# A change to a kernel

A Trainium2 kernel in raw Bass. Each change is traced through the code before it is run; then its result is given, and at the end why.

## The inputs

From the reference program:

~~~python
D_MODEL = 1024
BATCH = 1
SEQ = 512
DEPTH = 2
N_MIXERS = 4
HEAD_DIM = 64
N_HEADS = D_MODEL // HEAD_DIM
SWA_KV_HEADS = 4
SWA_WINDOW = 128
SWA_BLOCK = 128
NSA_KV_GROUPS = 2
NSA_CMP_LEN = 32
NSA_CMP_STRIDE = 16
NSA_SEL_LEN = 64
NSA_TOPK = 8
NSA_WINDOW = 512
NSA_QBLOCK = 64
NSA_FORCE_BONUS = 1.0e4
GLA_HEADS = 4
GLA_DK = D_MODEL // 2
GLA_DV = D_MODEL
GLA_GATE_RANK = 16
GLA_TAU = 16.0
GLA_CHUNK = 64
POOL_WINDOWS = (2, 4, 8, 16)
POOL_GROUP = D_MODEL // 4
MEM_LEN = 256
XATTN_HEADS = 4
FFN_DIM = 2816
DN_ALPHA = (2 * DEPTH) ** 0.25
DN_BETA = (8 * DEPTH) ** -0.25
LN_EPS = 1e-5
NEG_INF = -1e30
SWA_IN = N_HEADS * HEAD_DIM + 2 * SWA_KV_HEADS * HEAD_DIM
NSA_IN = N_HEADS * HEAD_DIM + 6 * NSA_KV_GROUPS * HEAD_DIM + 3 * N_HEADS
GLA_IN = 2 * GLA_DK + 2 * GLA_DV + GLA_GATE_RANK
kernel_name = 'hybrid_interleaved_deepnorm_macaron_block'
~~~

The reference program's inputs, by name, type and shape:

~~~text
x: float32 [1, 512, 1024]
mem: float32 [1, 256, 1024]
ln_g: float32 [2, 4, 1024]
ln_b: float32 [2, 4, 1024]
ffn1_w_gate: float32 [2, 1024, 2816]
ffn1_w_up: float32 [2, 1024, 2816]
ffn1_w_down: float32 [2, 2816, 1024]
ffn2_w_gate: float32 [2, 1024, 2816]
ffn2_w_up: float32 [2, 1024, 2816]
ffn2_w_down: float32 [2, 2816, 1024]
xattn_w_q: float32 [2, 1024, 1024]
xattn_w_kv: float32 [2, 1024, 2048]
xattn_w_o: float32 [2, 1024, 1024]
swa_w_in: float32 [1, 1024, 1536]
swa_sinks: float32 [1, 16]
swa_w_out: float32 [1, 1024, 1024]
nsa_w_in: float32 [1, 1024, 1840]
nsa_cmp_pos: float32 [1, 2, 32, 64]
nsa_cmp_w1: float32 [1, 2, 32, 64, 64]
nsa_cmp_w2: float32 [1, 2, 64, 64]
nsa_w_out: float32 [1, 1024, 1024]
gla_w_in: float32 [0, 1024, 3088]
gla_w_gate2: float32 [0, 16, 512]
gla_b_gate: float32 [0, 512]
gla_norm_g: float32 [0, 256]
gla_w_out: float32 [0, 1024, 1024]
pool_w: float32 [0, 4, 256, 256]
pool_scale: float32 [0, 1024]
~~~

## The kernel

This version passes the check below. Parts that the changes do not touch are left out, as marked.

~~~python
from contextlib import ExitStack
import numpy as np
import concourse.bass as bass
from concourse import mybir
ALU = mybir.AluOpType
ACT = mybir.ActivationFunctionType
AX = mybir.AxisListType
F32 = mybir.dt.float32
F32R = mybir.dt.float32r
I32 = mybir.dt.int32
P = 128
D = 1024
KC = D // P
SEQ = 512
NT = SEQ // P
MEM = 256
DEPTH = 2
HEADS = 16
FFN = 2816
FPARTS = (8, 7, 7)
NPAIR = sum(FPARTS)
NCMP = SEQ // 16 - 1
EPS = 1e-5
ALPHA = (2 * DEPTH) ** 0.25
MASKED = -1.0e34
# ... lines 26 to 32 stand in the diff
X_PARTS = (0, 1, 2, 4, 6, 8)
LAST = (3, 4, 5, 6, 7)
FILL = {0: ((0, 0, 1), (0, 1, 1), (0, 2, 2), (0, 4, 2), (0, 6, 1)),
        1: ((0, 7, 1), (0, 8, 2), (0, 10, 2), (0, 12, 2), (0, 14, 2)),
        2: ((1, 0, 1), (1, 1, 1), (1, 2, 1)),
        3: ((1, 3, 1), (1, 4, 1)),
        4: ((1, 5, 1), (1, 6, 1)),
        5: ((1, 8, 2), (1, 10, 2), (1, 12, 2), (1, 14, 2), (1, 7, 1))}
FILL_BEHIND = {1: (1, 3), 3: (3,), 4: (3,), 5: (1, 4)}
X_BANK = {0: (6, 4), 1: (6, 4), 4: (6, 5), 5: (6, 4)}
FILL_BANK = (5, 7)
MEMORY = {0: 1, 1: 2, 3: 3, 4: 4, 5: 5}
TOKENS = {"swa": {0: 1, 1: 2, 2: 3}, "nsa": {1: 2, 3: 3}}
OUT_BANK = (7, 6, 5)
UP_BANK = (2, 3, 4, 5)
FIRST_BANK = (2, 3, 4)
S_BANK = (4, 5, 6)
T_BANK = {"swa": (2, 3), "nsa": (2, 3, 1), "x": (2, 3)}
O_BANK = {"swa": (0,), "nsa": (0,), "x": (0, 1)}
SEEN = {"swa": ((3, 2, 1, 0),), "nsa": ((3, 2), (1, 0))}
TURNS = 6
Q_BANK = {"swa": (1, 7), "nsa": (7, 7)}
NSA_TOKENS = 2 * P + 3 * HEADS
NSA_Q = (-10, -7, -6, -4, -3, -2, -1, 1)
WITHIN = {"swa": (-1, 0, 1, 2, 4, 6), "nsa": (-10, -7, -6, -3, 7, 10, 13)}
SWA_Q = (-4, -4, -3, -2, 0, 0, 1, 2)
B_MEAN, B_RSTD, B_SHIFT, B_VAR = 0, 1, 2, 3
def head_pairs(kind):
    if kind == "swa":
        return [(i, i + 4) if e == 0 else (8 + i, 12 + i) for i in range(4) for e in range(2)]
    return [(c, c + 8) for c in range(8)]
def slope(head):
    return float(2.0 ** (-8.0 * (head + 1) / HEADS))
class Stage:
    def __init__(self, kind, layer, ln):
        self.kind, self.layer, self.ln = kind, layer, ln
        self.up, self.out, self.fill = [], [], []
# ... lines 70 to 81 left out
class Group:
    def __init__(self, count, n, pair, part, first, gate, up, base):
        self.count, self.n, self.pair, self.part, self.first = count, n, pair, part, first
        self.gate, self.up, self.base = gate, up, base
        self.i = pair - max(first, WHOLE)
# ... lines 87 to 90 left out
class Mixer:
    def __init__(self, kind):
# ... lines 93 to 97 left out
        for p in range(8):
            self.base.append(len(self.units))
            first = len(self.values)
            for br in (("swa",) if kind == "swa" else ("sel", "cmp", "win")):
# ... lines 102 to 111 left out
                for j in (3, 2, 1, 0):
                    need = n0 + 7 - 2 * j
                    whole = len(self.queries(j)) <= 2
                    for parts in ([[(0, j), (1, j)]] if whole else [[(0, j)], [(1, j)]]):
                        late = parts[0][0] if j == 0 and not whole else 0
# ... lines 117 to 121 left out
            self.values[first:] = sorted(self.values[first:], key=lambda v: v[-1].at)
# ... lines 123 to 128 left out
        self.after = [v[-1].at + behind for v in self.values]
# ... lines 130 to 176 left out
def plan():
# ... lines 178 to 182 left out
    for ln in range(NLN):
        layer, which = divmod(ln, 4)
        kind = ("ffn", ("swa", "nsa")[layer % 2], "x", "ffn")[which]
        st = Stage(kind, layer, ln)
        st.fill0 = fills
        if kind == "ffn":
            st.s0, st.g0, st.p0, st.groups = len(sizes), count, NPAIR * len([s for s in stages if s.kind == "ffn"]), []
            for part, nf in enumerate(FPARTS):
                st.up.append([(slab(), slab()) for _ in range(nf)])
                st.out.append([slab(nf) for _ in range(KC)])
                h0 = sum(FPARTS[:part])
                mine = [Group(count + p - max(h0, WHOLE), count - st.g0 + p - max(h0, WHOLE), p, part, h0,
                              *st.up[part][p - h0], st.s0 % SLOTS) for p in range(max(h0, WHOLE), h0 + nf)]
# ... lines 196 to 211 left out
def build(nc, io):
# ... lines 213 to 215 left out
    with ExitStack() as ctx:
# ... lines 217 to 221 left out
        x_hi = sb("x_hi", [P, KC, SEQ], F32R)
        x_lo = sb("x_lo", [P, KC, SEQ], F32R)
# ... lines 224 to 248 left out
        gated = [f2[:, 512 * i:512 * (i + 1)] for i in range(2)]
        hidden = [f2[:, 1024 + 512 * i:1536 + 512 * i] for i in range(2)]
# ... lines 251 to 274 left out
        comb = {1: (x_hi[:, 0:4, half[1]], x_lo[:, 0:4, half[1]]), 2: (rows4[0], rows4[1]), 3: (rows4[2], rows4[3]),
# ... lines 276 to 300 left out
        bank = [ctx.enter_context(nc.psum_tensor(f"bank{i}", [P, 512], F32)) for i in range(8)]
# ... lines 302 to 305 left out
        slab_done = sem("slab_done")
# ... lines 307 to 353 left out
        diff_ready, comb_hi, comb_lo = sem("diff_ready"), sem("comb_hi"), sem("comb_lo")
        of_pairs = {k: sem(k) for k in ("gated", "hidden", "hhi", "hlo")}
        for st in stages:
            if st.kind == "ffn":
                names = ()
            elif st.kind == "x":
                names = ("qhi", "qlo", "s", "nm", "p", "rinv", "pn", "t", "hi", "lo", "pv", "ohi", "olo")
            else:
                names = ("sink",) * (st.kind == "swa") + ("khi", "klo", "vhi", "vlo", "qhi", "qlo", "s", "add", "p", "rinv", "pn", "t", "ta", "td",
                         "pv", "ohi", "olo", "chain")
                if st.kind == "nsa":
                    names += ("stk", "stk2", "c1", "bsb", "hsum", "gelu", "c2", "chi", "clo", "gexp", "gate",
                              "zero", "post", "gated")
# ... lines 367 to 375 left out
        for st in ffns:
            for g in sum(st.groups, []):
                grouped[g.gate], grouped[g.up] = g, g
            for part in st.out:
                for j, s in enumerate(part):
                    turned_slot[s] = (st.s0 + j) % SLOTS
        def slot(s):
            return turned_slot.get(s, s % SLOTS)
        def plain(s):
            return s + 1 - len([x for x in grouped if x <= s])
        def same_slot(s):
            return max((x for x in range(s) if x not in grouped and slot(x) == slot(s)), default=None)
        def wait_lo(engine, s):
# ... lines 389 to 391 left out
            else:
                engine.wait_ge(lo_ready, plain(s) - before)
# ... lines 394 to 410 left out
        def by_token(st, b, i=None):
# ... lines 412 to 446 left out
        def _(sp):
            rows = {7: 0, 8: 0}
            for s, n in enumerate(sizes):
                if s >= RAW and s - RAW in grouped:
                    g = grouped[s - RAW]
                    if s - RAW == g.gate:
# ... lines 453 to 470 left out
        def _(pool):
            at = [0]
            def feed(upto):
                while at[0] <= min(upto, total - 1):
# ... lines 475 to 478 left out
                    pool.wait_ge(hi_ready, plain(s))
# ... lines 480 to 508 left out
            def base(st, j):
                pool.tensor_tensor(t[:, j, :], x_hi[:, j, :].bitcast(F32), x_lo[:, j, :].bitcast(F32),
                                   ALU.add).then_inc(base_in, 1)
            def ffn(st):
                feed(st.up[0][WHOLE - 1][1])
# ... lines 514 to 520 left out
            def out_bases(st, scratch, count, load=None):
                first = st.out[0][0]
                feed(first + 2)
                pool.wait_ge(scratch, count)
                for j in range(KC):
                    base(st, j)
                    if j == 2 or j >= 4:
                        feed(first + max(j, 3))
# ... lines 529 to 534 left out
            def mixer(st):
                z, M = st.sem, mixers[st.kind]
                order = kv_order(st.kind)
                if st.kind == "nsa":
                    pool.wait_ge(slab_done, plain(st.slab[order[0]] - 1))
# ... lines 540 to 557 left out
                for n in range(M.n + 1):
# ... lines 559 to 567 left out
                    if u.br == "cmp":
                        pool.tensor_tensor(r8.rearrange("p (a b h) -> p a b h", a=2, b=2),
                                           q8.rearrange("p (a b h) -> p a b h", a=2, b=2),
                                           gates[:, :, 2 * u.p:2 * u.p + 2].rearrange("p (b a) h -> p a b h", a=2),
                                           ALU.mult).then_inc(z["gated"], 1)
                        pool.wait_ge(z["gated"], u.p + 1)
# ... lines 574 to 600 left out
            def norm(st):
                first = (st.fill[-1][2] if st.fill else st.out[-1])[-1] + 1
                for j in range(KC):
                    if j == 0:
                        feed(first + (2 if len(st.fill) < 3 else 1))
                    elif j == 1:
                        feed(first + 2)
                    elif j == 6:
                        feed(first + 3)
                    pool.wait_ge(x_full, kept(stages[st.ln + 1], j))
                    pool.tensor_tensor(x_lo[:, j, :], t[:, j, :], x_hi[:, j, :].bitcast(F32),
# ... lines 612 to 628 left out
        def _(act):
            at = [0]
            def feed(upto):
                while at[0] <= min(upto, total - 1):
# ... lines 633 to 637 left out
                    if same_slot(s) is not None:
                        act.wait_ge(slab_done, plain(same_slot(s)))
# ... lines 640 to 658 left out
            for k in range(KC):
                act.wait_ge(x_in[(0, 1, 2, 2, 3, 3, 4, 4)[k]], 16)
                act.activation(x_hi[:, k, :], t[:, k, :], ACT.Copy).then_inc(xhi_ready, 1)
                if k == 0:
                    feed(0)
            feed(1)
            act.dma_start(lng[:], io["ln_g"]).then_inc(consts_in, 16)
            act.dma_start(lnb[:], io["ln_b"]).then_inc(consts_in, 16)
            act.dma_start(sinks[:], io["sinks"]).then_inc(consts_in, 16)
            act.dma_start(cw2[:], io["cmp_w2"]).then_inc(consts_in, 16)
            def memory_in():
                act.dma_start(mem_raw, io["mem"]).then_inc(mem_in, 16)
            def memory_round(n):
                act.wait_ge(mem_in, 16 * n)
                act.activation(mem_hi, mem_raw, ACT.Copy).then_inc(mem_hi_ready, 1)
            def ffn(st):
                z = st.sem
                def gate(pair):
                    act.wait_ge(slab_done, plain(st.up[0][pair][0]))
                    if pair >= 2:
                        act.wait_ge(z["hidden"], st.p0 + pair - 1)
                    act.activation(gated[pair % 2], bank[UP_BANK[2 * pair % 4]][:], ACT.Silu).then_inc(z["gated"], 1)
                def hi(pair, first):
                    act.wait_ge(z["hidden"], st.p0 + pair + 1)
                    act.activation(h_hi[:, pair - first, :], hidden[pair % 2], ACT.Copy).then_inc(z["hhi"], 1)
                def comb_round(i, order):
                    act.wait_ge(diff_ready, 4 * ffns.index(st) + order + 1)
                    act.activation(comb[i][0], diff[i - 1], ACT.Copy).then_inc(comb_hi, 1)
                def gate_round(g):
                    landed(act, g.gate)
                    if g.i:
                        act.wait_ge(m2, g.count)
# ... lines 691 to 704 stand in the diff
                    landed(act, g.up)
                    if g.i >= 2:
                        act.wait_ge(m4, g.count - 1)
                    else:
                        act.wait_ge(slab_done, plain(st.out[g.part - 1][7] if g.part else st.s0 + 3))
                    act.activation(w_up(g)[0], raw_half(g.up, 1), ACT.Copy).then_inc(up_hi, 1)
                def keep1(g):
                    act.wait_ge(m1, g.count + 1)
                    act.activation(snaps(g, 0), bank_a(g)[:, 0:256], ACT.Copy).then_inc(snap1, 1)
                def keep2(g):
                    act.wait_ge(m6, g.count + 1)
                    act.activation(snaps(g, 1), bank_a(g)[:, 0:256], ACT.Copy).then_inc(snap2, 1)
                def keep3(g):
                    act.wait_ge(m5, g.count + 1)
                    act.activation(snaps(g, 2), bank_a(g)[:, 0:256], ACT.Copy).then_inc(snap3, 1)
                def silu_first(g):
                    act.wait_ge(first_out, g.count + 1)
                    own = gated[g.pair % 2][:, half[0]]
                    act.activation(own, own, ACT.Silu)
                def silu_second(g):
                    act.wait_ge(m3, g.count + 1)
                    act.wait_ge(z["hidden"], st.p0 + g.pair - 1)
# ... lines 727 to 747 stand in the diff
                    for g in mine:
                        if before and before is not begin:
                            keep3(before)
                        if g is not begin:
                            keep1(g)
                        if g.next:
                            gate_round(g.next)
                        if before:
                            silu_second(before)
                        if g.next:
                            pair_round(g.next, 0)
                        keep2(g)
                        if g.next:
                            if g is begin:
                                keep3(g)
                            pair_round(g.next, 1)
                        else:
                            feed(st.out[part][0])
                        if before:
                            hi(before.pair, before.first)
                        silu_first(g)
                        if g.next:
                            up_round(g.next)
                        before = g
                    feed(st.out[part][1])
                    keep3(before)
                    silu_second(before)
                    feed(st.out[part][2])
                    hi(before.pair, before.first)
                    after = st.groups[part + 1][0] if part + 1 < len(FPARTS) else None
                    if not after and st.ln in MEMORY:
# ... lines 779 to 781 left out
                    for j in range(KC):
# ... lines 783 to 785 left out
                        if after and j == 5:
                            gate_round(after)
                            pair_round(after, 0)
                        elif after and j == 6:
                            pair_round(after, 1)
# ... lines 791 to 807 left out
            def norm(st):
                n0 = KC * st.ln
                done = [0]
                def fill(upto):
                    while done[0] < min(upto, len(st.fill)):
                        lay, c, ss = st.fill[done[0]]
                        act.wait_ge(slab_done, plain(ss[-1]))
# ... lines 815 to 836 left out
                for j in range(KC):
# ... lines 838 to 841 left out
                    else:
                        act.activation(x_hi[:, j, :], st.x_at(t, bank, j), ACT.Identity, bias=b).then_inc(xhi_ready, 1)
# ... lines 844 to 883 left out
            def mixer(st):
                z, M = st.sem, mixers[st.kind]
                sl = st.slab
                if st.kind == "swa":
                    feed(sl["v1"])
                    for c in range(2):
                        act.wait_ge(slab_done, plain(sl[f"ks{c}"]))
                        for half in range(2):
                            keys_round(st, 2 * c + half, bank[FIRST_BANK[c]])
                    act.wait_ge(slab_done, plain(sl["q0"]))
                    q_round(st, M, 0, bank[FIRST_BANK[2]])
                    feed(sl["q2"])
                else:
                    feed(sl["q0"] - 1)
                    for n, name in enumerate(("kc", "vc")):
                        act.wait_ge(slab_done, plain(sl[name]))
# ... lines 900 to 903 left out
                    for n, name in enumerate(("ks", "kw")):
                        act.wait_ge(slab_done, plain(sl[name]))
# ... lines 906 to 910 left out
                    act.wait_ge(slab_done, plain(sl["q0"]))
# ... lines 912 to 933 left out
                for n in range(M.end):
# ... lines 935 to 941 left out
                    if st.kind == "swa" and n == max(TOKENS["swa"]):
                        act.wait_ge(slab_done, plain(sl["v1"]))
# ... lines 944 to 948 left out
                    for p in M.q_rounded(n):
                        act.wait_ge(slab_done, plain(sl[f"q{p}"]))
# ... lines 951 to 958 left out
            def values_nsa(st, k):
# ... lines 960 to 964 left out
                else:
                    act.wait_ge(slab_done, plain(st.slab["gl"]))
# ... lines 967 to 988 left out
            def cross(st):
                z, sl = st.sem, st.slab
                def q_copy(c):
# ... lines 992 to 994 left out
                    act.wait_ge(slab_done, plain(sl[f"q{c}"]))
                    act.activation(h_hi[:, 4 + 2 * (h % 2) + f, :], b[:], ACT.Copy, scale=1 / 16).then_inc(z["qhi"], 1)
                def turned(h, j):
# ... lines 998 to 1000 left out
                    act.activation(pt[:, j, :], bank[T_BANK["x"][j]][:], ACT.Copy).then_inc(z["hi"], 1)
# ... lines 1002 to 1039 left out
        def _(dve):
# ... lines 1041 to 1044 left out
            def remainder(s):
                dve.wait_ge(hi_ready, plain(s))
                dve.tensor_tensor(w_lo[:, slot(s), :], w_raw[:, s % RAW, :], w_hi[:, slot(s), :].bitcast(F32),
                                  ALU.subtract).then_inc(lo_dve, 1)
            for k in range(KC):
                dve.wait_ge(xhi_ready, k + 1)
                dve.tensor_tensor(x_lo[:, k, :], t[:, k, :], x_hi[:, k, :].bitcast(F32),
# ... lines 1052 to 1054 left out
            def out_chunk(st, part, j):
# ... lines 1056 to 1064 left out
                if not last:
                    dve.wait_ge(slab_done, plain(st.out[part][j]))
# ... lines 1067 to 1075 left out
                if j == 0:
                    dve.wait_ge(slab_done, plain(st.out[part][0]))
# ... lines 1078 to 1092 left out
                dve.wait_ge(slab_done, plain(st.out[part][j]))
# ... lines 1094 to 1114 left out
            def norm(st):
# ... lines 1116 to 1136 left out
                def lo(j):
                    dve.wait_ge(xhi_ready, KC * (st.ln + 1) + j + 1)
                    dve.wait_ge(scaled, n0 + j + 1)
                    dve.scalar_tensor_tensor(out=x_lo[:, j, :], in0=st.x_at(t, bank, j), scalar=lnb[:, st.ln, j:j + 1],
                                             in1=x_hi[:, j, :].bitcast(F32), op0=ALU.add,
                                             op1=ALU.subtract).then_inc(x_ready, 1)
# ... lines 1143 to 1163 left out
                for j in range(KC):
                    scale(j)
                    if j and st is not final and not st.keeps:
                        lo(j - 1)
# ... lines 1168 to 1172 left out
                if st is not final and not st.keeps:
                    lo(KC - 1)
                fill(len(st.fill))
            def ffn(st):
                z = st.sem
                def hid(pair, up, scalar):
                    if pair >= 2:
                        dve.wait_ge(z["hhi"], st.p0 + pair - 1)
                        dve.wait_ge(z["hlo"], st.p0 + pair - 1)
                    dve.wait_ge(z["gated"], st.p0 + pair + 1)
                    dve.scalar_tensor_tensor(out=hidden[pair % 2], in0=gated[pair % 2], scalar=scalar, in1=up, op0=ALU.mult,
                                             op1=ALU.mult).then_inc(z["hidden"], 1)
                def whole(pair):
                    dve.wait_ge(slab_done, plain(st.up[0][pair][1]))
                    hid(pair, bank[UP_BANK[(2 * pair + 1) % 4]][:], 0.5)
                def lo(pair, first):
                    dve.wait_ge(z["hhi"], st.p0 + pair + 1)
                    dve.tensor_tensor(h_lo[:, pair - first, :], hidden[pair % 2], h_hi[:, pair - first, :].bitcast(F32),
                                      ALU.subtract).then_inc(z["hlo"], 1)
                d0 = 4 * ffns.index(st)
                def differences(which):
                    k1, k2 = t[:, 0:4, :], t[:, 4:8, :]
                    if which == 1:
                        dve.tensor_tensor(diff[0], k1[:, :, half[0]], k1[:, :, half[1]], ALU.subtract).then_inc(diff_ready, 1)
                    elif which == 2:
                        dve.wait_ge(diff_ready, d0 + 1)
                        dve.scalar_tensor_tensor(out=diff[1], in0=diff[0], scalar=-1.0, in1=k2[:, :, half[1]], op0=ALU.mult,
                                                 op1=ALU.subtract).then_inc(diff_ready, 1)
                    elif which == 3:
                        dve.tensor_tensor(diff[2], k2[:, :, half[1]], k1[:, :, half[1]], ALU.subtract).then_inc(diff_ready, 1)
                    else:
                        dve.wait_ge(diff_ready, d0 + 2)
                        dve.scalar_tensor_tensor(out=diff[3], in0=diff[1], scalar=-1.0, in1=k2[:, :, half[0]], op0=ALU.mult,
                                                 op1=ALU.subtract).then_inc(diff_ready, 1)
                def comb_rest(i, order):
                    dve.wait_ge(comb_hi, d0 + order + 1)
                    dve.tensor_tensor(comb[i][1], diff[i - 1], comb[i][0].bitcast(F32), ALU.subtract).then_inc(comb_lo, 1)
                def sums_first(g):
                    landed(dve, g.up)
# ... lines 1212 to 1214 left out
                    dve.tensor_tensor(wsum[:, 1024:1536], raw_half(g.up, 0), raw_half(g.up, 1), ALU.add).then_inc(wsum_ready, 1)
                    landed(dve, g.gate)
                    dve.tensor_tensor(wsum[:, 512:1024], raw_half(g.gate, 0), raw_half(g.up, 0),
                                      ALU.add).then_inc(wsum_ready, 1)
                def sums_second(g):
                    dve.wait_ge(wsum_ready, 4 * g.count + 1)
                    dve.tensor_tensor(wsum[:, 0:512], wsum[:, 1024:1536], raw_half(g.gate, 0), ALU.add).then_inc(wsum_ready, 1)
                    dve.wait_ge(wsum_ready, 4 * g.count + 3)
                    dve.tensor_tensor(wsum[:, 1536:2048], wsum[:, 0:512], raw_half(g.gate, 1), ALU.add).then_inc(wsum_ready, 1)
                def gate_rest(g):
                    dve.wait_ge(gate_hi, g.count + 1)
                    hi, lo = w_gate(g)
                    dve.tensor_tensor(lo, raw(g.gate), hi.bitcast(F32), ALU.subtract).then_inc(gate_lo, 1)
                def pair_rest(g):
                    hi, rest = w_pair(g, 0)
                    dve.wait_ge(pair_hi, 2 * g.count + 1)
                    dve.tensor_tensor(rest, wsum[:, 0:1024], hi.bitcast(F32), ALU.subtract).then_inc(pair_lo, 1)
                def late_rest(g):
                    hi, rest = w_pair(g, 1)
                    dve.wait_ge(pair_hi, 2 * g.count + 2)
                    dve.tensor_tensor(rest, wsum[:, 1024:2048], hi.bitcast(F32), ALU.subtract).then_inc(late_lo, 1)
                def up_rest(g):
                    hi, rest = w_up(g)
                    dve.wait_ge(up_hi, g.count + 1)
                    dve.tensor_tensor(rest, raw_half(g.up, 1), hi.bitcast(F32), ALU.subtract).then_inc(up_lo, 1)
                def first(g):
                    dve.wait_ge(snap1, g.count + 1)
                    dve.wait_ge(m2, g.count + 1)
                    dve.tensor_tensor(gated[g.pair % 2][:, half[0]], snaps(g, 0), bank_b(g)[:, half[1]],
                                      ALU.add).then_inc(first_out, 1)
                def up2(g):
                    dve.wait_ge(snap3, g.count + 1)
                    dve.wait_ge(m7, g.count + 1)
                    dve.tensor_tensor(bank_b(g)[:, half[1]], snaps(g, 2), bank_b(g)[:, half[0]], ALU.add).then_inc(up2_out, 1)
                def up1(g):
                    dve.wait_ge(snap2, g.count + 1)
                    dve.wait_ge(m4, g.count + 1)
                    dve.tensor_tensor(bank_b(g)[:, half[0]], snaps(g, 1), bank_b(g)[:, half[0]], ALU.add).then_inc(up1_out, 1)
                    dve.wait_ge(up1_out, g.count + 1)
                    hid(g.pair, bank_b(g)[:], -0.5)
                begin = st.groups[0][0]
                if st.ln:
# ... lines 1257 to 1282 stand in the diff
                        if before:
                            up2(before)
                        if g.i == 1:
                            first(g)
                        if g.next:
                            sums_first(g.next)
                        if g.i != 1 and g is not begin:
                            first(g)
                        if g.next:
                            sums_second(g.next)
                            if g is not begin:
                                gate_rest(g.next)
                            pair_rest(g.next)
                        if before:
                            up1(before)
                        if g.next:
                            late_rest(g.next)
                        if before:
                            lo(before.pair, before.first)
                        if g.next:
                            up_rest(g.next)
                        before = g
                    up2(before)
                    up1(before)
                    lo(before.pair, before.first)
                    after = st.groups[part + 1][0] if part + 1 < len(FPARTS) else None
                    for j in range(KC):
                        out_chunk(st, part, j)
                        if after and j == 4:
                            sums_first(after)
                            sums_second(after)
                        elif after and j == 5:
                            gate_rest(after)
# ... lines 1316 to 1318 left out
                    if after:
                        up_rest(after)
# ... lines 1321 to 1336 left out
            def mixer(st):
# ... lines 1338 to 1371 left out
                def gate(k):
                    g = gates[:, NT - 1 - k, :]
                    dve.wait_ge(z["gexp"], k + 1)
                    link(dve.tensor_scalar(g, g, 1.0, None, ALU.add))
                    dve.reciprocal(g, g).then_inc(z["gate"], 1)
                    dve.wait_ge(z["gate"], k + 1)
                if st.kind == "nsa":
                    gate(0)
                    gate(1)
# ... lines 1381 to 1395 left out
                def biased(u):
# ... lines 1397 to 1420 left out
                    if st.kind == "swa":
                        bias, first = dist[:, 896 - w:896], nsinks[:, 2 * u.p + u.half:2 * u.p + u.half + 1]
# ... lines 1423 to 1425 left out
                    else:
                        bias, first, dst = dist[:, 512 - w:512], 3.0e38, dst[:, 0:w]
                    dve.tensor_tensor_reduce(dst, src[:, 0:w], bias, -slope(h), first, ALU.add, ALU.min,
                                             negm[:, c:c + 1]).then_inc(z["add"], 1)
                for n in range(M.end):
                    if n < M.n:
                        biased(M.units[n])
                    if st.kind == "nsa" and n - 3 in TOKENS["nsa"]:
                        gate(TOKENS["nsa"][n - 3])
# ... lines 1435 to 1443 left out
                    if st.kind == "swa" and n == max(TOKENS["swa"]):
                        dve.wait_ge(slab_done, plain(st.slab["v1"]))
# ... lines 1446 to 1456 left out
            def cross(st):
# ... lines 1458 to 1467 left out
                for h in range(4):
# ... lines 1469 to 1478 left out
                    for j in range(2):
                        dve.wait_ge(z["hi"], 2 * h + j + 1)
                        dve.tensor_tensor(pt[:, 2 + j, :], bank[T_BANK["x"][j]][:], pt[:, j, :].bitcast(F32),
                                          ALU.subtract).then_inc(z["lo"], 1)
# ... lines 1483 to 1499 left out
        def _(pe):
            def chunk(s, dst, m_hi, m_lo, k, n, moving=SEQ):
# ... lines 1502 to 1507 left out
                if k == n - 1:
                    last.then_inc(slab_done, 1)
            def product(s, dst, m_hi, m_lo, n):
                for k in range(n):
                    chunk(s, dst, m_hi, m_lo, k, n)
            def together(st, group):
                group = [(s, dst, 2 * (n == 2)) for n, (s, dst) in enumerate(group)]
                for k in range(KC):
                    w = slice(k * P, (k + 1) * P)
                    pe.wait_ge(xhi_ready, KC * st.ln + k + 1)
                    for s, dst, behind in group:
                        if k == 0:
                            pe.wait_ge(hi_ready, plain(s))
                        pe.matmul(dst, w_hi[:, slot(s), w], x_hi[:, k, :], start=k == 0, stop=False)
                    if k == KC - 1:
                        break
                    for s, dst, behind in group:
# ... lines 1525 to 1527 left out
                        if m >= 0:
                            pe.matmul(dst, w_lo[:, slot(s), m * P:(m + 1) * P], x_hi[:, m, :], start=False, stop=False)
                    pe.wait_ge(x_ready, KC * st.ln + k + 1)
                    for s, dst, behind in group:
                        pe.matmul(dst, w_hi[:, slot(s), w], x_lo[:, k, :], start=False, stop=False)
                for s, dst, behind in group:
                    for m in range(KC - 1 - behind, KC):
                        pe.matmul(dst, w_lo[:, slot(s), m * P:(m + 1) * P], x_hi[:, m, :], start=False, stop=False)
                    pe.wait_ge(x_ready, KC * (st.ln + 1))
                    pe.matmul(dst, w_hi[:, slot(s), (KC - 1) * P:KC * P], x_lo[:, KC - 1, :], start=False,
                              stop=True).then_inc(slab_done, 1)
            def alone(st, s, dst):
                pe.wait_ge(hi_ready, plain(s))
                for k in range(KC):
                    pe.wait_ge(xhi_ready, KC * st.ln + k + 1)
                    pe.matmul(dst, w_hi[:, slot(s), k * P:(k + 1) * P], x_hi[:, k, :], start=k == 0, stop=False)
                wait_lo(pe, s)
                for k in range(KC):
                    pe.matmul(dst, w_lo[:, slot(s), k * P:(k + 1) * P], x_hi[:, k, :], start=False, stop=False)
                for k in range(KC):
                    pe.wait_ge(x_ready, KC * st.ln + k + 1)
                    last = pe.matmul(dst, w_hi[:, slot(s), k * P:(k + 1) * P], x_lo[:, k, :], start=False,
                                     stop=k == KC - 1)
                last.then_inc(slab_done, 1)
            def first_slab(s, dst):
                pe.wait_ge(pool_set, 5)
                warm(10)
                pe.wait_ge(hi_ready, plain(s))
                for k in range(KC + 2):
                    if k < KC:
                        pe.wait_ge(xhi_ready, k + 1)
                        pe.matmul(dst, w_hi[:, slot(s), k * P:(k + 1) * P], x_hi[:, k, :], start=k == 0, stop=False)
                    if 1 <= k <= KC:
                        pe.wait_ge(x_ready, k)
                        pe.matmul(dst, w_hi[:, slot(s), (k - 1) * P:k * P], x_lo[:, k - 1, :], start=False, stop=False)
                    if k == 2:
                        wait_lo(pe, s)
                    if k >= 2:
                        last = pe.matmul(dst, w_lo[:, slot(s), (k - 2) * P:(k - 1) * P], x_hi[:, k - 2, :], start=False,
                                         stop=k == KC + 1)
                last.then_inc(slab_done, 1)
            def by_pass(s, dst):
                pe.wait_ge(hi_ready, plain(s))
                for k in range(KC):
                    pe.matmul(dst, w_hi[:, slot(s), k * P:(k + 1) * P], x_hi[:, k, :], start=k == 0, stop=False)
                for k in range(KC):
                    pe.matmul(dst, w_hi[:, slot(s), k * P:(k + 1) * P], x_lo[:, k, :], start=False, stop=False)
                wait_lo(pe, s)
                for k in range(KC):
                    last = pe.matmul(dst, w_lo[:, slot(s), k * P:(k + 1) * P], x_hi[:, k, :], start=False,
                                     stop=k == KC - 1)
                last.then_inc(slab_done, 1)
            def token_major(ss, b, i, src_hi, src_lo, width):
# ... lines 1581 to 1583 left out
                for k in range(KC):
                    if width == NSA_TOKENS:
                        w = slice(k * width, (k + 1) * width)
                        hi, lo = [m[:, a:a + len(ss), :].rearrange("p s d -> p (s d)")[:, w] for m in (w_hi, w_lo)]
                        dst = b
                    else:
                        w = slice(k * P, (k + 1) * P)
                        hi, lo = w_hi[:, a:a + len(ss), w], w_lo[:, a:a + len(ss), w]
                        dst = b.rearrange("p (s d) -> p s d", d=P)
                    pe.matmul(dst, src_hi[:, k, rows], hi, start=k == 0, stop=False)
                    pe.matmul(dst, src_lo[:, k, rows], hi, start=False, stop=False)
                    last = pe.matmul(dst, src_hi[:, k, rows], lo, start=False, stop=k == KC - 1)
                return last
            def out_slab(st, part, j, chunks):
# ... lines 1598 to 1601 left out
                for k in chunks:
# ... lines 1603 to 1611 left out
                    if j == 0 or (st.kind != "ffn" and j < 3):
                        pe.wait_ge(z["hlo"] if st.kind == "ffn" else z["olo"], (st.p0 if st.kind == "ffn" else 0) + h0 + k + 1)
                    chunk(s, bank[OUT_BANK[j % 3]][:], h_hi, h_lo, k, n)
            def fill_slabs(st, m, chunks=range(KC)):
# ... lines 1616 to 1634 left out
                if KC - 1 in chunks:
                    last.then_inc(slab_done, 2)
# ... lines 1637 to 1677 left out
                pe.wait_ge(lead_ready, st.ln + 1)
                pe.matmul(bank[B_SHIFT][:], ones8[:], lead, start=True, stop=True).then_inc(shift_ready, 1)
            def out(st, part, begun):
                n = FPARTS[part] if st.kind == "ffn" else KC
                for j in range(KC):
                    out_slab(st, part, j, range(begun.get(j, 0), n))
                    if j == (1 if st.kind == "ffn" else 2) and part == len(st.out) - 1:
                        shift(st)
            def quarter(dst, w, i, moving, begin, rest, done):
                hi, lo = w
                m_hi, m_lo = moving
                columns = [slice(512 * i + P * k, 512 * i + P * k + P) for k in range(4)]
                for k, c in enumerate(columns):
                    pe.matmul(dst, hi[:, c], m_hi[:, k, :], start=begin and k == 0, stop=False, skip_group_check=True)
                for k, c in enumerate(columns):
                    pe.matmul(dst, hi[:, c], m_lo[:, k, :], start=False, stop=False, skip_group_check=True)
                pe.wait_ge(*rest)
                for k, c in enumerate(columns):
                    last = pe.matmul(dst, lo[:, c], m_hi[:, k, :], start=False, stop=k == 3, skip_group_check=True)
                last.then_inc(done, 1)
            def x_block(rows, cols):
                k = slice(4 * rows, 4 * rows + 4)
                return x_hi[:, k, half[cols]], x_lo[:, k, half[cols]]
            def ffn(st):
                z = st.sem
                c0 = 4 * ffns.index(st)
                def prod1(g):
                    if g.n == 1:
                        pe.wait_ge(z["hidden"], st.p0 + WHOLE)
                    else:
                        pe.wait_ge(z["gated"], st.p0 + max(g.pair - 1, WHOLE))
# ... lines 1709 to 1715 stand in the diff
                    pe.wait_ge(pair_hi, 2 * g.count + 2)
# ... lines 1717 to 1729 stand in the diff
                def prod6(g):
                    if g.n == 0:
                        pe.wait_ge(comb_lo, c0 + 1)
                    pe.wait_ge(snap1, g.count + 1)
                    pe.wait_ge(pair_hi, 2 * g.count + 1)
                    quarter(bank_a(g)[:, 0:256], w_pair(g, 0), 0, comb[2], False, (pair_lo, g.count + 1), m6)
                def prod7(g):
                    if g.n == 0:
                        pe.wait_ge(comb_lo, c0 + 2)
                    pe.wait_ge(first_out, g.count + 1)
                    quarter(bank_b(g)[:, half[0]], w_pair(g, 0), 1, comb[3], False, (pair_lo, g.count + 1), m7)
                group = [(st.up[0][0][0], bank[2][:]), (st.up[0][0][1], bank[3][:]), (st.up[0][1][0], bank[4][:])]
                if st.ln:
                    together(st, group)
                else:
                    first_slab(*group[0])
                    by_pass(*group[1])
# ... lines 1747 to 1756 stand in the diff
                        prod1(g)
                        prod2(g)
                        if before:
                            prod3(before)
                        prod6(g)
                        if before:
                            prod4(before)
                        prod7(g)
                        prod5(g)
                        before = g
                    out_slab(st, part, 0, range(0, 3))
                    prod3(before)
                    out_slab(st, part, 0, range(3, 5))
                    prod4(before)
                    out_slab(st, part, 0, range(5, nf - 1))
                    out_slab(st, part, 1, range(0, 3))
                    out(st, part, {0: nf - 1, 1: 3})
            def fill_banks(st):
                if st.ln:
                    before = stages[st.ln - 1]
                    if before.fill:
                        pe.wait_ge(fill_lo, before.fill0 + len(before.fill))
            def q_chunk(st, M, p, k):
                if k == 0:
                    if st.kind == "nsa":
                        pe.wait_ge(st.sem["qlo"], 2 * p)
                    elif p > 2:
                        pe.wait_ge(st.sem["qlo"], 2 * p - 2)
                    if p == 1 and st.kind == "nsa":
                        pe.wait_ge(st.sem["gexp"], 1)
                    elif p == 2 and st.kind == "swa":
                        pe.wait_ge(st.sem["vlo"], 1)
                chunk(st.slab[f"q{p}"], bank[M.q_bank(p)][:], x_hi, x_lo, k, KC)
# ... lines 1790 to 1837 left out
            def values(st, M, v):
# ... lines 1839 to 1850 left out
                begin, end = v == M.first_value(p), v == M.last_value(p)
                ring = len(O_BANK[st.kind])
                if begin and p >= ring:
                    pe.wait_ge(z["olo"], p - ring + 1)
                elif begin and p == 0 and st.kind == "swa":
                    pe.wait_ge(z["vhi"], 1)
                    pe.wait_ge(z["vlo"], 1)
                elif begin and p == 0:
# ... lines 1859 to 1868 left out
                for n, (half, j, probs) in enumerate(parts):
                    rows, i0 = slice(64 * half, 64 * half + 64), M.queries(j)[0]
                    o = dst[rows, P * i0:P * (i0 + len(M.queries(j)))]
                    last = pe.matmul(o, vals[:, b, j, rows], probs, start=begin and n < 2, stop=end and n >= len(parts) - 2,
                                     skip_group_check=True)
                last.then_inc(z["pv"], 1)
            def mixer(st):
                z, M, sl = st.sem, mixers[st.kind], st.slab
                if st.kind == "swa":
                    alone(st, sl["ks0"], bank[2][:])
                    product(sl["ks1"], bank[3][:], x_hi, x_lo, KC)
                    product(sl["q0"], bank[4][:], x_hi, x_lo, KC)
# ... lines 1881 to 1883 left out
                else:
                    together(st, [(sl["kc"], bank[2][:]), (sl["vc"], bank[3][:]), (sl["ks"], bank[4][:])])
                    fill_banks(st)
                    product(sl["kw"], bank[5][:], x_hi, x_lo, KC)
                    product(sl["q0"], bank[6][:], x_hi, x_lo, KC)
# ... lines 1889 to 1938 left out
            def tokens(st, k):
                sl = st.slab
                if st.kind == "swa":
                    last = token_major([sl["v0"], sl["v1"]], bank[k // 2][:, 256 * (k % 2):256 * (k % 2) + 256], k, x_hi, x_lo,
                                       256)
                    if k == NT - 1:
                        last.then_inc(slab_done, 2)
                    return
                last = token_major([sl["vs"], sl["vw"], sl["gl"]], bank[(7, 0, 1, 2)[k]][:, 0:NSA_TOKENS], NT - 1 - k, x_hi,
                                   x_lo, NSA_TOKENS)
                if k == NT - 1:
                    last.then_inc(slab_done, 3)
# ... lines 1951 to 1956 left out
            def cross(st):
                z, sl = st.sem, st.slab
                alone(st, sl["q0"], bank[2][:])
                product(sl["q1"], bank[3][:], x_hi, x_lo, KC)
                product(sl["q2"], bank[4][:], x_hi, x_lo, KC)
                fill_banks(st)
                def q(c):
                    if c >= 5:
                        pe.wait_ge(z["qlo"], c - 1)
                    product(sl[f"q{c}"], bank[(7, 6)[c % 2]][:], x_hi, x_lo, KC)
# ... lines 1967 to 1982 left out
                def turn_x(h, j):
                    pe.wait_ge(z["pn"], 4 * h + 4)
                    if h:
                        pe.wait_ge(z["lo"], 2 * h - 1 + j)
# ... lines 1987 to 1992 left out
                def values_x(h, f):
# ... lines 1994 to 1996 left out
                    for j in range(2):
                        pe.wait_ge(z["lo"], 2 * h + j + 1)
# ... lines 1999 to 2042 left out
def lay_out(a):
    w8, w7 = [], []
    mem_slabs = [slabs(w) for w in a["xattn_w_kv"]]
    def ffn(i, gate, up, down):
        g, u = slabs(a[gate][i]), slabs(a[up][i])
# ... lines 2048 to 2053 left out
    def mixer(kind):
        w_in, w_out = a[kind + "_w_in"][0], a[kind + "_w_out"][0]
        heads = [h for pair in head_pairs(kind) for h in pair]
# ... lines 2057 to 2087 left out
    swa_heads = [h for pair in head_pairs("swa") for h in pair]
# ... lines 2089 to 2092 left out
    after = np.concatenate([pos[:, :, 1:], np.zeros_like(pos[:, :, :1])], 2)
# ... lines 2094 to 2116 left out
~~~

## The check

Each version is built for the chip and then run in the instruction-level simulator with its race detector on. The run must end, and the outputs must be finite and agree with the reference within bounds. A version can fail by a data race, a semaphore race, a deadlock, NaN or inf, wrong values, a read of memory that it has not written, or a refusal by the build. The simulator fills memory that was never written with NaN and refuses most reads of bytes that still belong to an earlier tile.

## Change 1, to the kernel above

~~~diff
--- before.py
+++ after.py
@@ -26,7 +26,7 @@
 EMPTY = -1.0e29
 SLOTS = 4
 RAW = 3
-WHOLE = 3
+WHOLE = 2
 SLAB = KC * P
 NLN = 4 * DEPTH
 KEEPS = (2, 3, 6)
@@ -691,14 +691,14 @@
                     elif g.part:
                         act.wait_ge(slab_done, plain(st.out[g.part - 1][4]))
                     else:
-                        act.wait_ge(slab_done, plain(st.s0 + 4))
+                        act.wait_ge(slab_done, plain(st.s0))
                     act.activation(w_gate(g)[0], raw(g.gate), ACT.Copy).then_inc(gate_hi, 1)
                 def pair_round(g, second):
                     act.wait_ge(wsum_ready, 4 * g.count + 3 + second)
                     if g.i >= 2:
                         act.wait_ge((m7, m3)[second], g.count - 1)
                     elif g.i == 1:
-                        act.wait_ge(slab_done, plain(st.out[g.part - 1][6] if g.part else st.s0 + 5))
+                        act.wait_ge(slab_done, plain(st.out[g.part - 1][6] if g.part else st.s0 + 2))
                     act.activation(w_pair(g, second)[0], wsum[:, 1024 * second:1024 * second + 1024],
                                    ACT.Copy).then_inc(pair_hi, 1)
                 def up_round(g):
@@ -727,21 +727,19 @@
                     act.activation(gated[g.pair % 2][:, half[1]], bank_a(g)[:, 0:256], ACT.Silu).then_inc(z["gated"], 1)
                 begin = st.groups[0][0]
                 feed(st.up[0][WHOLE - 1][1])
+                comb_round(2, 1)
+                gate_round(begin)
                 gate(0)
-                comb_round(2, 1)
+                pair_round(begin, 0)
                 hi(0, 0)
                 gate(1)
                 comb_round(3, 2)
+                pair_round(begin, 1)
                 hi(1, 0)
+                keep1(begin)
+                act.wait_ge(slab_done, plain(st.s0 + 3))
+                comb_round(1, 0)
                 comb_round(4, 3)
-                pair_round(begin, 0)
-                gate_round(begin)
-                gate(2)
-                pair_round(begin, 1)
-                hi(2, 0)
-                keep1(begin)
-                act.wait_ge(slab_done, plain(st.s0 + 5))
-                comb_round(1, 0)
                 up_round(begin)
                 for part, mine in enumerate(st.groups):
                     before = None
@@ -1257,26 +1255,24 @@
                     dve.wait_ge(x_full, kept(st, KC - 1))
                 differences(1)
                 differences(2)
-                differences(3)
-                whole(0)
-                lo(0, 0)
-                comb_rest(2, 0)
-                differences(4)
-                whole(1)
-                lo(1, 0)
-                comb_rest(3, 1)
+                gate_rest(begin)
                 sums_first(begin)
                 sums_second(begin)
-                comb_rest(4, 2)
-                gate_rest(begin)
+                whole(0)
+                comb_rest(2, 0)
                 pair_rest(begin)
-                whole(2)
+                lo(0, 0)
+                differences(3)
+                whole(1)
+                first(begin)
+                comb_rest(3, 1)
                 late_rest(begin)
-                lo(2, 0)
-                first(begin)
-                comb_rest(1, 3)
+                lo(1, 0)
+                comb_rest(1, 2)
+                differences(4)
+                comb_rest(4, 3)
+                up_rest(begin)
                 gate_rest(begin.next)
-                up_rest(begin)
                 for part, mine in enumerate(st.groups):
                     before = None
                     for g in mine:
@@ -1709,7 +1705,7 @@
                     pe.wait_ge(gate_hi, g.count + 1)
                     quarter(bank_a(g)[:, 0:256], w_gate(g), 0, x_block(0, 0), True, (gate_lo, g.count + 1), m1)
                 def prod2(g):
-                    pe.wait_ge(z["hidden"], st.p0 + max(g.pair - 1, 2))
+                    pe.wait_ge(z["hidden"], st.p0 + max(g.pair - 1, WHOLE - 1))
                     quarter(bank_b(g)[:, half[1]], w_gate(g), 1, x_block(1, 0), True, (gate_lo, g.count + 1), m2)
                 def prod3(g):
                     pe.wait_ge(snap3, g.count + 1)
@@ -1717,13 +1713,13 @@
                     quarter(bank_a(g)[:, 0:256], w_pair(g, 1), 1, x_block(1, 1), False, (late_lo, g.count + 1), m3)
                 def prod4(g):
                     if g.n == 0:
-                        pe.wait_ge(comb_lo, c0 + 3)
+                        pe.wait_ge(comb_lo, c0 + 4)
                     pe.wait_ge(up_hi, g.count + 1)
                     pe.wait_ge(up2_out, g.count + 1)
                     quarter(bank_b(g)[:, half[0]], w_up(g), 0, comb[4], False, (up_lo, g.count + 1), m4)
                 def prod5(g):
                     if g.n == 0:
-                        pe.wait_ge(comb_lo, c0 + 4)
+                        pe.wait_ge(comb_lo, c0 + 3)
                     pe.wait_ge(snap2, g.count + 1)
                     pe.wait_ge(pair_hi, 2 * g.count + 2)
                     quarter(bank_a(g)[:, 0:256], w_pair(g, 1), 0, comb[1], False, (late_lo, g.count + 1), m5)
@@ -1747,10 +1743,6 @@
                     by_pass(*group[2])
                 fill_banks(st)
                 product(st.up[0][1][1], bank[5][:], x_hi, x_lo, KC)
-                pe.wait_ge(z["gated"], st.p0 + 1)
-                product(st.up[0][2][0], bank[2][:], x_hi, x_lo, KC)
-                pe.wait_ge(z["hidden"], st.p0 + 1)
-                product(st.up[0][2][1], bank[3][:], x_hi, x_lo, KC)
                 for part, nf in enumerate(FPARTS):
                     before = None
                     for g in st.groups[part]:
~~~

### Trace

1. The hunks in diff order.
- `WHOLE` 3 to 2: pair 2 becomes a quartered group. Part 0 has groups for pairs 2..7 (six), parts 1 and 2 seven each.
- ACT waits: `gate_round` from `st.s0 + 4` to `st.s0`; `pair_round` for `g.i == 1` from `s0 + 5` to `s0 + 2`.
- ACT prologue: reordered, `gate(2)` and `hi(2, 0)` removed, the wait before `comb_round(1, 0)` now on `s0 + 3`.
- DVE prologue: reordered, `whole(2)` and `lo(2, 0)` removed, `comb_rest` order now 2, 3, 1, 4.
- PE: `prod2` floor `WHOLE - 1`; `prod4` and `prod5` swap their `comb_lo` counts; two whole products removed from banks 2 and 3, with their `gated` and `hidden` waits.

2. Slots. With `SLOTS = 4`, the whole slabs are now s0..s0+3, one in each slot from base = s0 % 4. Does a rounding land on weights still being read? The part-1 waits name out slabs 4 (gate), 6 (pair, i = 1) and 7 (up), which `turned_slot` puts in base, base+2 and base+3. The old part-0 waits were s0+4 (base), s0+5 (base+1) and s0+3 (base+3). Each `w_pair(g, second)` is 1024 wide, a full slot. These fit one layout: gate in base, the odd-i pair in base+1 and base+2, up halves in base+3, the even-i pair elsewhere. The bodies of `w_gate`, `w_pair` and `w_up` are left out, so this is inferred. Under it the new counts are exact: s0 frees base, s0+2 frees base+1 and base+2 because `slab_done` rises in PE order, and the unchanged s0+3 frees base+3.

3. Combination order. ACT now issues `comb_round` for 2, 3, 1, 4, so `comb_hi` reaches 1, 2, 3, 4 for those. DVE calls `comb_rest(2, 0)`, `(3, 1)`, `(1, 2)`, `(4, 3)`, waiting for d0+1..d0+4 in the same order. `comb_lo` then means 2, 3, 1, 4. `prod6` uses comb[2] at c0+1, `prod7` comb[3] at c0+2, `prod5` comb[1] at c0+3, `prod4` comb[4] at c0+4. Every pair agrees. The second argument of `comb_round` is the `diff_ready` index, still (2,1), (3,2), (1,0), (4,3), and DVE issues differences 1, 2, 3, 4 in that order.

4. Is comb[1] written over live x? It occupies `x_hi[:, 0:4, half[1]]` and the same part of `x_lo`. The last whole product is s0+3, and ACT waits on it before `comb_round(1, 0)`. The products read `x_block(0, 0)`, `(1, 0)` and `(1, 1)`, none of which is rows 0..3 with half 1. `differences` read `t`, not x. The overwrite closes on `act.wait_ge(slab_done, plain(st.s0 + 3))`.

5. Deadlock, by hand for the first FFN.
- DVE raises `diff_ready` to 2 and stops in `gate_rest(begin)` on `gate_hi`.
- ACT passes `comb_round(2, 1)`, then `gate_round(begin)` needs slab s0, which the PE computes without waiting on either engine's prologue.
- `gate_hi` reaches 1; DVE runs the four sums. `whole(0)` needs s0+1 and `gated` 1; ACT's `gate(0)` gives the latter.
- `pair_round(begin, 0)` needs `wsum_ready` 3, already issued before `whole(0)`. `pair_rest` gets `pair_hi` 1, and `lo(0, 0)` gets `hhi` from `hi(0, 0)`.
- `differences(3)` releases ACT's `comb_round(3, 2)`; `gate(1)` feeds `whole(1)`.
- `first(begin)` needs m2 and `snap1`. ACT gets to `keep1` through `pair_round(begin, 1)` (`wsum_ready` 4) and `hi(1, 0)` (`hidden` 2), both issued earlier on DVE. `prod1` needs `gated` 2, `prod2` needs `hidden` 1.
- `comb_round(1, 0)` lets `comb_rest(1, 2)` pass; only then comes `differences(4)`, which releases `comb_round(4, 3)`. DVE's `up_rest(begin)` follows `up_round(begin)`.
- `gate_rest(begin.next)` needs ACT's `gate_round` at the loop head, which waits for m2 at 1.
No cycle appears. A middle trip keeps the old loop unchanged.

6. Raw slots. `RAW = 3`: begin.gate (s0+4) follows the remainder of s0+1, and begin.up (s0+5) follows s0+2. Both engines call `feed(st.up[0][WHOLE - 1][1])`, now s0+3, before needing them. The `plain` counts are rebuilt from `grouped`, so removed whole slabs leave no stale count.

7. PSUM. Which banks can `bank_a` and `bank_b` take for pair 2? Their definitions are left out. The old floor for `prod2` was hidden 2 at pair 3; that is bank 4, last read by `gate(1)`, which `hidden` 2 covers. Now pair 2 takes banks 2 and 4, last read by `gate(0)` and `gate(1)`. `prod1` waits for `gated` 2 and `prod2` for `hidden` 1, which suffice. Pair 3 takes banks 3 and 0: `prod1` waits for `hidden` WHOLE = 2 and `prod2` for max(2, 1) = 2, which suffice. The PSUM page of the Trainium skill makes a same bank and quadrant overlap between engines an error; these waits order such accesses.

8. Double buffers. `gated[0]` for pair 2 was last used by pair 0: `first` follows m2, which follows `hidden` 1. `silu_second` waits for `hidden` at pair - 1 = 1. `hid(2)` waits for `hhi` and `hlo` at 1, which `hi(0, 0)` and `lo(0, 0)` give. The removed `whole(2)` and `lo(2, 0)` are replaced by the loop's `up1` and `lo(before.pair, ...)`.

9. Last trip. Part 0 formerly ended at i = 4 and now ends at i = 5; parts 1 and 2 still end at i = 6. Under step 2 the last pair of part 0 now lies in base+1 and base+2, the slots of out slabs 1 and 2. Is their rounding held until m7 and m3 of pair 7? ACT calls `feed(st.out[part][1])` after the loop and `feed(st.out[part][2])` after `silu_second(before)`, which waits for m3 of the last group, so slot base+2 is covered for ACT's share. For base+1, m7 of pair 7 must come from the waits inside `feed`; those lines are left out. The PE issues `prod7` for the last group before any out product, so such a wait could not deadlock. `keep2(last)` only shows m6, one product earlier. This remains the one unseen guard.

10. Moved scratch. `snaps`, `diff` and the even-i pair buffer may share memory; their placement is left out. `keep1(begin)` now precedes `differences(4)` and `pair_round(begin, 0)` precedes `comb_rest(2, 0)`; nothing printed shows an overlap there.

11. Weighing. Counts and engine order close in the printed lines. The riskiest new access is the write of comb[1] into `x_hi`, closed by the wait on `plain(st.s0 + 3)`. A data race over the out slabs at the end of part 0, from the changed parity, is the most plausible failure, but no printed line establishes it. The forecast is a pass.

Verdict before the run: it passes the check (chance of passing: 64 in 100).

### Result

The version passed the check. It also gave the right result on a Trainium2 chip.

## Why change 1 passed

A near version deadlocked:

~~~text
DeadlockException: Deadlock detected!
simulate(): machine quiescent with 22 timeline(s) still parked — deadlock:
  core 0 I-1025: parked on SemWait { wait: SyncWait { sync_type: semaphore, id: 103, ant_name: Some("hi_ready"), wait_mode: sem_ge_imm, wait_value: Some(5), wait_reg: None }, receive_overhead_ns: 35 }
  core 0 I-11996: parked on SemWait { wait: SyncWait { sync_type: semaphore, id: 166, ant_name: Some("snap2"), wait_mode: sem_ge_imm, wait_value: Some(1), wait_reg: None }, receive_overhead_ns: 12 }
[cut]
~~~

From that version to this one:

~~~diff
--- before.py
+++ after.py
@@ -1270,8 +1270,8 @@
                 lo(1, 0)
                 comb_rest(1, 2)
-                gate_rest(begin.next)
                 differences(4)
                 comb_rest(4, 3)
                 up_rest(begin)
+                gate_rest(begin.next)
                 for part, mine in enumerate(st.groups):
                     before = None
~~~

The place that could most easily break is the end of the DVE prologue. `gate_rest(begin.next)` waits for `gate_hi` at begin's count + 2. Only `gate_round(g.next)` at the head of ACT's group loop supplies that increment, and ACT reaches it after `comb_round(4, 3)`. That call waits for the fourth `diff_ready` increment, which `differences(4)` on DVE produces.

In this version `differences(4)`, `comb_rest(4, 3)` and `up_rest(begin)` all precede `gate_rest(begin.next)`, so ACT can always reach the loop head.

The near version puts `gate_rest(begin.next)` before `differences(4)`. DVE then holds for `gate_hi`, ACT holds for `diff_ready`, and neither moves. The printed message names neither wait. It shows `snap2` at 1, likely the PE in `prod5(begin)`: `keep2(begin)`, which raises it, lies behind the blocked `comb_round(4, 3)`. The `hi_ready` wait at 5 is likely a downstream engine whose feed has stopped.

The kernel before the change was protected by `differences(4)` standing before `whole(1)`, far ahead of `gate_rest(begin.next)`. The deciding rule comes from the code: each engine's stream meets its waits in program order, so an increment that another engine needs cannot stand behind a wait which that engine satisfies only after it has that increment.

The trace in hindsight. The forecast was right. Step 5 decided it: it walks DVE and ACT to `differences(4)`, which releases `comb_round(4, 3)`, and then to `gate_rest(begin.next)`, fed by the loop head. Step 11 nevertheless names the comb[1] write as the riskiest access.

Step 9 is false in "m6, one product earlier": in the last trip the PE issues `prod6(g)`, `prod4(before)`, `prod7(g)`, so m6 stands two products before m7. Step 10 is false in "`pair_round(begin, 0)` precedes `comb_rest(2, 0)`": the two run on ACT and DVE, and no printed wait puts one before the other.

Step 2's slot layout was inferred from left-out `w_gate`, `w_pair` and `w_up`; step 7's banks rested on left-out definitions. Steps 9 and 10 left the feed guard and the scratch placement open. The simulator's pass shows no race there in its run; the chip run gave the right result.

To carry over. When a two-engine prologue is reordered, check for every wait on one engine that no increment the other engine needs before supplying it stands behind that wait, including waits for the next group that are fed only from the loop head.
